# A change to a kernel

A Trainium2 kernel in raw Bass. Each change is traced through the code before it is run; then its result is given, and at the end why.

## The inputs

From the reference program:

~~~python
D_MODEL = 1024
BATCH = 1
SEQ = 256
DEPTH = 2
DEC_BATCH = 1
DEC_SEQ = 256
PAST_LEN = 128
N_MIXERS = 2
N_A_LAYERS = (DEPTH + 1) // 2
N_B_LAYERS = DEPTH // 2
N_HEADS = 4
HEAD_DIM = D_MODEL // N_HEADS
CHUNK = 128
N_GATE_COLS = 4 * N_HEADS
M_INIT = -1e30
HEAD_NORM_EPS = 1e-6
CONV_W = 3
N_EXPERTS = 16
N_GROUPS = 4
EXPERTS_PER_GROUP = N_EXPERTS // N_GROUPS
TOP_K = 2
D_EXPERT = 256
LN_EPS = 1e-5
ALPHA = (2.0 * DEPTH) ** 0.25
BETA = (8.0 * DEPTH) ** -0.25
kernel_name = "hybrid_mlstm_shortconv_grouped_moe_encoder"
F32 = jnp.float32
_drawn_inputs = setup_inputs
def setup_inputs(seed: int = 0) -> dict:
    key = jax.random.key(seed)
    ks = jax.random.split(key, 20)
    d = D_MODEL
    i_bias = _normal(ks[5], (N_A_LAYERS, 2, N_HEADS), 0.1)
    f_bias = jnp.linspace(3.0, 6.0, N_HEADS, dtype=F32)[None, None, :] + _normal(ks[6], (N_A_LAYERS, 2, N_HEADS), 0.1)
    b_gate = jnp.stack([i_bias, f_bias], axis=2).reshape(N_A_LAYERS, N_GATE_COLS)
    return {
        "x_prompt": _normal(ks[0], (BATCH, SEQ, d), 1.0),
        "x_sample": _normal(ks[1], (DEC_BATCH, DEC_SEQ, d), 1.0),
        "router_w": _normal(ks[2], (d, N_EXPERTS), d ** -0.5),
        "router_b": _normal(ks[3], (N_EXPERTS,), 0.01),
        "mlstm_w_in": _normal(ks[4], (N_A_LAYERS, d, 4 * d + N_GATE_COLS), d ** -0.5),
        "mlstm_b_gate": b_gate,
        "mlstm_norm_g": 1.0 + _normal(ks[7], (N_A_LAYERS, d), 0.02),
        "mlstm_w_out": _normal(ks[8], (N_A_LAYERS, d, d), BETA * d ** -0.5),
        "conv_w_in": _normal(ks[9], (N_B_LAYERS, d, 3 * d), d ** -0.5),
        "conv_w": _normal(ks[10], (N_B_LAYERS, CONV_W, d), CONV_W ** -0.5),
        "conv_w_out": _normal(ks[11], (N_B_LAYERS, d, d), BETA * d ** -0.5),
        "ln1_g": 1.0 + _normal(ks[12], (DEPTH, d), 0.02),
        "ln1_b": _normal(ks[13], (DEPTH, d), 0.02),
        "moe_w_gu": _normal(ks[14], (DEPTH, N_EXPERTS, d, 2 * D_EXPERT), d ** -0.5),
        "moe_w_down": _normal(ks[15], (DEPTH, N_EXPERTS, D_EXPERT, d), BETA * D_EXPERT ** -0.5),
        "ln2_g": 1.0 + _normal(ks[16], (DEPTH, d), 0.02),
        "ln2_b": _normal(ks[17], (DEPTH, d), 0.02),
    }
def setup_inputs(seed=0):
    import zlib
    import numpy as np
    out = dict(_drawn_inputs(seed))
    spreads = {}
    factors = {}
    for name, (base, spread) in spreads.items():
        noise = np.random.default_rng([zlib.crc32(name.encode()), seed]).standard_normal(out[name].shape)
        drawn = base * np.exp(spread * noise) if base else spread * noise
        out[name] = __import__('jax').numpy.asarray(drawn.astype(out[name].dtype))
    for name, factor in factors.items():
        out[name] = (out[name] * factor).astype(out[name].dtype)
    return out
~~~

## The kernel

This version passes the check below. Parts that the changes do not touch are left out, as marked.

~~~python
from contextlib import ExitStack
import concourse.bass as bass
from concourse import mybir
ALU = mybir.AluOpType
ACT = mybir.ActivationFunctionType
AX = mybir.AxisListType
F32 = mybir.dt.float32
F32R = mybir.dt.float32r
I32 = mybir.dt.int32
U32 = mybir.dt.uint32
P = 128
NO_ROW = 2048.0
# ... lines 13 to 15 left out
        self.engine, self.sem, self.n, self.turn = engine, sem, 0, 0
# ... lines 17 to 19 left out
    def wait(self, but=0):
        self.engine.wait_ge(self.sem, self.turn + self.n - but)
    def loop(self, turn, per_turn):
        self.turn, self.before, self.per_turn = turn * per_turn, self.n, per_turn
# ... lines 24 to 26 left out
def trunk(nc, gate_cols, router_cols, x_prompt, x_sample, router_w, router_b, mlstm_w_in, mlstm_b_gate, mlstm_norm_g, mlstm_w_out,
          conv_w_in, conv_w, conv_w_out, ln1_g, ln1_b, moe_w_gu, moe_w_down, ln2_g, ln2_b,
          y_prompt, y_sample, PLACES=P):
    S = x_prompt.shape[1]
    D = x_prompt.shape[2]
    T = 2 * S
    NT = T // P
    KC = D // P
# ... lines 35 to 38 left out
    HD = D // NH
# ... lines 40 to 45 left out
    assert (S, D, NT, KC, NH, HD, FE) == (256, 1024, 4, 8, 4, 256, 256)
# ... lines 47 to 53 left out
    before = []
# ... lines 55 to 60 left out
    with ctx:
# ... lines 62 to 70 left out
        ln_g = sb("ln_g", [P, D])
        ln_b = sb("ln_b", [P, D])
# ... lines 73 to 75 left out
        earlier = sb("earlier", [P, P], F32R)
# ... lines 77 to 88 left out
        eps_ln = sb("eps_ln", [P, 1])
# ... lines 90 to 97 left out
        mean_var = sb("mean_var", [P, NT, 2])
        std = sb("std", [P, NT])
# ... lines 100 to 122 left out
        ps = ctx.enter_context(nc.psum_tensor("ps", [P, 8, 512], F32))
        x_dram = [nc.dram_tensor(f"x_of_experts_{n}", (T, D), F32, kind="Internal").ap() for n in range(2)]
        m_dram = nc.dram_tensor("running_maxima", (NH, 2 * T), F32, kind="Internal").ap()
        y_dram = [nc.dram_tensor(f"expert_out_{n}", (2 * T, D), F32, kind="Internal").ap() for n in range(2)]
        def raw(slot):
            return arena[:, slot * UNIT:(slot + 1) * UNIT]
# ... lines 129 to 173 left out
        y_back = [raw(slot).rearrange("p (k d) -> p k d", k=2) for slot in (8, 9, 10, 11)]
# ... lines 175 to 179 left out
        zeros = ln_b[:, 2 * S:D]
# ... lines 181 to 225 left out
        s_stat = sem("norm_stats_ready")
        s_std = sem("norm_std_ready")
# ... lines 228 to 251 left out
        s_ysum = sem("results_summed")
# ... lines 253 to 282 left out
        s_dve = sem("vector_steps")
# ... lines 284 to 300 left out
        def wait_x(eng, call, t):
            if t < NT - 1:
                eng.wait_ge(s_xr, (NT - 1) * call + t + 1)
            else:
                eng.wait_ge(s_xr3, call + 1)
        block = ctx.enter_context(nc.Block())
        @block.sync
        def _(sp):
# ... lines 309 to 311 left out
            def load(slot, src, k):
                sp.dma_start(raw(slot).rearrange("p (k n) -> p k n", k=k), src).then_inc(s_raw[slot], 16)
# ... lines 314 to 320 left out
            for part, half in GROUPS:
                for kh in range(2):
                    if u >= RING1:
                        sp.wait_ge(s_lo, u - RING1 + 1)
                    load(u % RING1, rows4(w_in, 4 * kh, part * D + half * CG), 4)
# ... lines 326 to 333 left out
            def stores(call, targets, source, sem):
                for t in range(NT):
                    wait_x(sp, call, t)
# ... lines 337 to 370 left out
            def late_loads(layer):
# ... lines 372 to 374 left out
                with sp.If(n > PLACES):
# ... lines 376 to 379 left out
                    for r in range(1, ROUNDS):
                        with sp.Fori(0, E) as e:
# ... lines 382 to 384 left out
                            for k in range(2):
                                sp.dma_start(raw(9 + k).rearrange("p (k n) -> p k n", k=4), rows4(gu, 4 * k, 0)
                                             ).then_inc(L["w"], 16)
                            sp.dma_start(raw(8).rearrange("p (k n) -> p k n", k=2),
# ... lines 389 to 415 left out
            order = [(cw_in, part * D + half * CG) for half in range(2) for part in (1, 2, 0)]
# ... lines 417 to 439 left out
        def _(pe):
# ... lines 441 to 510 left out
            def first_tile_sum(layer):
# ... lines 512 to 520 left out
                for half in range(2):
                    place_rows(0, half, last_hot, (last_hi, last_lo), True).then_inc(s_ysum, 1)
            def tile_sum(layer, t, halves=(0, 1)):
                pe.wait_ge(s_ax, NT * layer + t + 1)
                for half in halves:
# ... lines 526 to 529 left out
                    place_rows(t, half, last_hot, (last_hi, last_lo), True).then_inc(s_ysum, 1)
# ... lines 531 to 733 left out
            def experts(layer):
# ... lines 735 to 780 left out
                def down(e, j, turn, left):
# ... lines 782 to 787 left out
                    def part(a, w, first, last):
                        for half in range(2):
                            for k in range(2):
                                at = slice(k * D + half * CG, k * D + (half + 1) * CG)
# ... lines 792 to 836 left out
            def late_experts(layer, n):
                L = late[layer]
                with pe.If(n > PLACES):
# ... lines 840 to 843 left out
                    for r in range(1, ROUNDS):
# ... lines 845 to 850 left out
                        with pe.Fori(0, E) as e:
# ... lines 852 to 859 left out
                            for k in range(KC):
                                ins = pe.matmul(ps[:, 2, :], late_xT[:, k, :],
                                                raw(9 + k // 4)[:, (k % 4) * CG:(k % 4 + 1) * CG],
# ... lines 863 to 870 left out
                            for half in range(2):
                                for k in range(2):
                                    ins = pe.matmul(ps[:, 5 + half, :], h_T[:, 0, k, :],
                                                    raw(8)[:, k * D + half * CG:k * D + (half + 1) * CG],
# ... lines 875 to 931 left out
            tile_sum(0, 3, (1,))
            pe.wait_ge(s_lo, SPLIT_CONV + 1)
            request_remainder(0)
            request_rounded(1)
            conv_T(2)
            conv_T(3)
            request_remainder(1)
            pe.wait_ge(s_xtl, 24)
            second_request(0)
            second_request(1)
            for half in range(2):
                for g in range(3):
                    for kh in range(2):
                        if half == 0 and g == 0:
                            continue
                        pe.wait_ge(s_lo, half * 6 + (SPLIT_CONV + 2 * g + kh + 1))
                        wait = nothing
                        if kh == 0 and half == 1 and g < 2:
                            wait = lambda c, g=g: pe.wait_ge(s_hev, 4 + 4 * g + (c + 1))
                        if kh == 0 and g == 2:
                            wait = lambda c: pe.wait_ge(s_cev, half * 4 + (c + 1))
                        unit_features(kh, kh, 4 * ((3 * half + g) % 2), wait, kh == 1)
            def chunks_ready(kh, t):
                if t == 0:
                    pe.wait_ge(s_glx, 4 * (kh + 1))
                if kh == 0:
                    pe.wait_ge(s_hev, 12 + t + 1)
            out_projection(1, SPLIT_CONV + 12, chunks_ready)
            router(1)
            late_experts(1, experts(1))
            first_tile_sum(1)
            open_last(1)
            for t in range(1, NT):
                tile_sum(1, t)
        @block.scalar
        def _(act):
            def unit_hi(n, slot, loaded, parity):
                act.wait_ge(s_raw[slot], loaded)
                act.wait_ge(s_hl, n + 1)
                act.activation(w_hi[:, parity, :], raw(slot), ACT.Copy).then_inc(s_hi, 1)
            def halves_hi(stage, tiles=range(NT)):
                for t in tiles:
                    for half in range(2):
                        act.wait_ge(s_tr, 8 * stage + 2 * t + half + 1)
                        bank = 4 * half + t if stage < 3 else 2 * t + half
                        act.activation(xt_hi[:, 4 * half:4 * half + 4, t * P:(t + 1) * P],
# ... lines 978 to 985 stand in the diff
                    if t >= 2 and half == 0:
                        act.wait_ge(s_lg, NT * layer + t - 1)
                    act.activation(zT[:, t % 2, 4 * half:4 * half + 4, :],
                                   ps[:, 4 * half + t, :].rearrange("p (c s) -> p c s", c=4), ACT.Copy
                                   ).then_inc(s_za, 1)
                for t in range(NT - 1):
                    root(2 * layer, t)
                    evacuate(t, 0)
                    evacuate(t, 1)
                evacuate(3, 0)
                unit_hi(SPLIT0[layer], 0, raw_count(1 + 2 * layer, 0), 0)
                evacuate(3, 1)
                root(2 * layer, 3)
                act.activation(warm[:, layer, 0:1], eps_ln[:, :], ACT.Exp)
                act.wait_ge(s_rsoft, 2 * layer + 1)
                act.activation(r_prob, r_log, ACT.Exp).then_inc(s_rsoft, 1)
                unit_hi(SPLIT0[layer] + 1, 1, raw_count(1 + 2 * layer, 1), 1)
            halves_hi(0, range(2))
            act.wait_ge(s_par, 16)
            act.activation(gate_w_hi[:, :, :], gate_w[:, :, :], ACT.Copy).then_inc(s_act, 1)
            halves_hi(0, range(2, NT))
            for u in range(2):
                unit_hi(u, u, raw_count(0, u), u)
            act.wait_ge(s_soft, 1)
            act.activation(rows_l, rows_l, ACT.Exp).then_inc(s_soft, 1)
            act.wait_ge(s_soft, 2)
            act.activation(rows_l, rows_l, ACT.Ln, bias=1.0).then_inc(s_soft, 1)
            def evacuate(G, c):
                part, half = GROUPS[G]
                wait_bank(act, G, 2 * G + 1, c)
                bank = ps[:, c, :]
                if part == 0:
                    act.activation(qT[:, half * 4 + c, :], bank, ACT.Copy).then_inc(s_free, 1)
                elif part == 1:
                    act.activation(kT[:, half * 4 + c, :], bank, ACT.Copy, scale=HD ** -0.5).then_inc(s_free, 1)
                elif part == 2:
                    act.activation(v_ext[:, c, 2 * half:2 * half + 2, 0:HD],
                                   bank.rearrange("p (h d) -> p h d", h=2), ACT.Copy).then_inc(s_free, 1)
                else:
                    act.activation(o_sig[:, c, half * CG:(half + 1) * CG], bank, ACT.Sigmoid).then_inc(s_free, 1)
            def head_exp(i):
                act.wait_ge(s_e, i + 1)
                act.activation(exps[:, i % 2, :], exps[:, i % 2, :], ACT.Exp).then_inc(s_exp, 1)
            def forward_scale(i):
                h, b = HEADS[i]
                act.wait_ge(s_rec, i + 1)
                for it in range(2):
                    act.activation(qT[:, 2 * h + it, b * S:(b + 1) * S], ps[:, 4 + it, 0:HD], ACT.Copy,
                                   scale=den_rec[:, i, it:it + 1]).then_inc(s_fwd, 1)
            def head_root(half):
                act.wait_ge(s_hh, 4 * half + 4)
                act.activation(head_std[:, 4 * half:4 * half + 4, :], head_mv[:, 4 * half:4 * half + 4, :, 1], ACT.Sqrt,
                               bias=eps_head[:, :]).then_inc(s_hstd, 1)
# ... lines 1039 to 1070 left out
            for u in range(16):
                if u:
                    unit_hi(u + 1, (u + 1) % RING1, raw_count(0, u + 1), (u + 1) % 2)
                if u == 4:
                    act.wait_ge(s_cols, 1)
                    act.activation(exp_neg_m[:, :, :, :], cols[:, 1], ACT.Exp, scale=-1.0).then_inc(s_em, 1)
# ... lines 1077 to 1086 left out
            def residual_in_bank(t):
                return act.activation(ps[:, 2 * t:2 * t + 2, :], x_back[:, t, :].rearrange("p (b n) -> p b n", b=2),
                                      ACT.Copy, scale=ALPHA if t < 2 else 1.0)
            def residual_scaled(t):
                return act.activation(x_back[:, t, :], x_back[:, t, :], ACT.Copy, scale=ALPHA)
# ... lines 1092 to 1101 left out
            def experts(layer):
# ... lines 1103 to 1115 left out
                def down_hi(e, j, turn):
# ... lines 1117 to 1121 left out
                    act.activation(dn_hi, raw(3 * j + 2), ACT.Copy).then_inc(s_dhi, 1)
                def last_down_hi():
                    act.wait_ge(s_raw[11], raw_count(1 + 2 * layer, 11, 3))
                    act.wait_ge(s_hl, SPLIT0[layer] + 2 * E - 1 + HL_CREDIT)
                    act.activation(w_hi[:, 0, :], raw(11), ACT.Copy).then_inc(s_dhi, 1)
                def result_read(e, j):
# ... lines 1128 to 1132 left out
                    act.activation(ye[:, j % 2, :], ps[:, 5:7, :].rearrange("p b n -> p (b n)"), ACT.Copy,
                                   scale=gate_slot[:, e:e + 1]).then_inc(s_ye, 1)
                def near_result_hi():
                    act.wait_ge(s_dn, E - 2 + (c0 + 1))
                    for half in range(2):
                        act.activation(near_hi[:, 2 * half:2 * half + 2, :],
                                       ps[:, 5 + half, :].rearrange("p (c n) -> p c n", c=2), ACT.Copy,
                                       scale=gate_slot[:, E - 2:E - 1]).then_inc(s_lhi, 1)
                def last_result_hi():
                    act.wait_ge(s_dn, E - 1 + (c0 + 1))
                    for half in range(2):
                        act.activation(last_hi[:, 2 * half:2 * half + 2, :],
                                       ps[:, 5 + half, :].rearrange("p (c n) -> p c n", c=2), ACT.Copy,
                                       scale=gate_slot[:, E - 1:E]).then_inc(s_lhi, 1)
# ... lines 1147 to 1169 left out
                act.activation(warm[:, layer, 1:2], eps_ln[:, :], ACT.Silu)
                gathered_hi(0, 0)
                units(1, 1, 0, 0)
                gathered_hi(1, 1)
                silu(0, 0)
                units(1, 1, 0, 1)
                down_hi(0, 0, 0)
                for e in range(E - 1):
                    step(e, e % 4, e // 4, E - e)
                act.wait_ge(s_routed, layer + 1)
                n = act.value_load(most[0:1, 0:1], min_val=0, max_val=T)
                residual_scaled(3).then_inc(s_xs, 1)
                step(E - 1, 3, 3, 1)
                return n
            def late_experts(layer, n):
                L = late[layer]
                with act.If(n > PLACES):
                    act.wait_ge(s_sca[0], scattered[0] * (layer + 1))
                    for r in range(1, ROUNDS):
                        with act.Fori(0, E) as e:
                            n = e + ((r - 1) * E + 1)
                            act.wait_ge(L["tr"], n)
                            act.activation(late_xT.rearrange("p c s -> p (c s)"),
                                           ps[:, 0:2, :].rearrange("p b n -> p (b n)"), ACT.Copy).then_inc(L["xt"], 1)
                            act.wait_ge(L["gu"], n)
                            act.activation(silu_g[:, 0, :], ps[:, 2, 0:FE], ACT.Silu).then_inc(L["silu"], 1)
                            act.wait_ge(L["htr"], n)
                            act.activation(h_T[:, 0].rearrange("p k s -> p (k s)"), ps[:, 4, 0:2 * P], ACT.Copy
                                           ).then_inc(L["ht"], 1)
                            act.wait_ge(L["dn"], n)
                            act.activation(ye[:, 0, :], ps[:, 5:7, :].rearrange("p b n -> p (b n)"), ACT.Copy,
                                           scale=gate_cur[:, 0:1]).then_inc(L["ye"], 1)
                            act.wait_ge(L["sca"], n * 16)
                    act.wait_ge(L["tr"], E * (ROUNDS - 1) + 1)
                    for t in range(2):
                        residual_in_bank(t).then_inc(L["xt"], 1)
                    act.wait_ge(L["y"], 16 * 5)
                    for t in range(2, NT):
                        residual_scaled(t).then_inc(L["xt"], 1)
                    act.wait_ge(L["ys"], 3)
            late_experts(0, experts(0))
            act.activation(warm[:, 0, 2:3], eps_ln[:, :], ACT.Sqrt)
            root(1, 0)
            last_residuals(0)
            root(1, 1)
            halves_hi(3, (0,))
# ... lines 1216 to 1223 stand in the diff
            def g_hi(c):
                act.activation(xt_hi[:, c, :], g_T[:, c, :], ACT.Copy).then_inc(s_ghx, 1)
            for half in range(2):
                conv_hi(6 * half + 2)
                conv_hi(6 * half + 3)
                for c in range(4):
                    wait_bank(act, half * 3 + 10, half * 6 + (SPLIT_CONV + 1), c)
                    act.activation(c_T[:, c, :], ps[:, 4 * half + c, :], ACT.Copy).then_inc(s_cev, 1)
                conv_hi(6 * half + 4)
                conv_hi(6 * half + 5)
                conv_hi(6 * half + 6)
                if half == 0:
                    conv_hi(7)
            act.wait_ge(s_hev, 12)
            act.wait_ge(s_hl, SPLIT_CONV + 11 + HL_CREDIT)
            for c in range(4):
                g_hi(c)
            act.wait_ge(s_hl, SPLIT_CONV + 12 + HL_CREDIT)
            for c in range(4, KC):
                act.wait_ge(s_hev, 16 + c - 3)
                g_hi(c)
            for n in (13, 14, 15):
                unit_hi(SPLIT_CONV + n, n % RING2, raw_count(2, n), n % 2)
            mixer_norm(1)
            late_experts(1, experts(1))
# ... lines 1249 to 1256 stand in the diff
            def do(ins):
                step_done(ins)
                step_done.wait()
            def unit_lo(n, slot, parity):
                dve.wait_ge(s_hi, n + 1)
                dve.tensor_tensor(w_lo[:, parity, :], raw(slot), w_hi[:, parity, :].bitcast(F32), ALU.subtract
                                  ).then_inc(s_lo, 1)
            def half_lo(stage, t):
                for half in range(2):
                    dve.wait_ge(s_xth, 8 * min(stage, 2) + 2 * t + half + 1)
                    hb = xt_hi[:, 4 * half:4 * half + 4, t * P:(t + 1) * P]
                    bank = 4 * half + t if stage < 3 else 2 * t + half
                    dve.tensor_tensor(xt_lo[:, 4 * half:4 * half + 4, t * P:(t + 1) * P],
                                      ps[:, bank, :].rearrange("p (c s) -> p c s", c=4),
                                      hb.bitcast(F32), ALU.subtract).then_inc(s_xtl, 1)
            def expert_norm(call):
                layer = call // 2
                def halves(a):
                    return a.rearrange("p (b n) -> p b n", b=2)
                def total(t):
                    return ps[:, 2 * t:2 * t + 2, :]
                def stat(t):
                    for hf in range(2):
                        dve.wait_ge(s_ysum, 2 * NT * layer + 2 * t + hf + 1)
                        step_done(dve.bn_stats(stats[:, t, hf, :], total(t)[:, hf, :]))
                    step_done.wait()
                    dve.bn_aggr(mean_var[:, t, :], stats[:, t, :, :].rearrange("p a b -> p (a b)")
                                ).then_inc(s_stat, 1)
# ... lines 1285 to 1294 stand in the diff
                                             in1=ln_b[:, :], op0=ALU.mult, op1=ALU.add
                                             ).then_inc(s_xr if t < NT - 1 else s_xr3, 1)
                stat(0)
                scale_and_shift(0)
                stat(1)
                scale_and_shift(1)
                if call == 1:
                    half_lo(3, 0)
# ... lines 1303 to 1309 stand in the diff
                    half_lo(3, 3)
                    dve.wait_ge(s_plo, 2)
                    dve.engine_nop().then_inc(s_lo, 1)
            dve.engine_nop().then_inc(s_hl, HL_CREDIT)
            dve.engine_nop().then_inc(s_free, BANK_CREDIT)
            dve.engine_nop().then_inc(s_hev, 4)
            dve.memset(v_ext[:, :, :, HD:VW], 1.0).then_inc(s_dve, 1)
            step_done.n += 1
            half_lo(0, 0)
            half_lo(0, 1)
            dve.wait_ge(s_act, 1)
            dve.tensor_tensor(gate_w_lo[:, :, :], gate_w[:, :, :], gate_w_hi[:, :, :].bitcast(F32), ALU.subtract
                              ).then_inc(s_small, 1)
            half_lo(0, 2)
            half_lo(0, 3)
            for u in range(2):
                unit_lo(u, u, u)
            dve.wait_ge(s_gmm, 1)
            dve.wait_ge(s_gbl, 16)
            dve.tensor_scalar(gates_T, ps[0:16, 4, :], gate_b[:, :], None, ALU.add).then_inc(s_gb, 1)
            dve.wait_ge(s_rows, 64)
            dve.scalar_tensor_tensor(out=rows_l, in0=rows_f, scalar=-1.0, in1=rows_f, op0=ALU.mult, op1=ALU.min
                                     ).then_inc(s_soft, 1)
            dve.wait_ge(s_soft, 3)
            do(dve.scalar_tensor_tensor(out=rows_f, in0=rows_f, scalar=0.0, in1=rows_l, op0=ALU.min,
                                        op1=ALU.subtract))
            unit_lo(2, 2, 0)
            def along(rows, r, b):
                part = rows[:, r, b * S:(b + 1) * S]
                return part[:, ::-1] if r else part
            for r in range(2):
                for b in range(2):
                    step_done(dve.tensor_tensor_scan(along(rows_c, r, b), along(rows_f, r, b), along(rows_f, r, b),
                                                     0.0, ALU.add, ALU.bypass))
            step_done.wait()
            do(dve.tensor_tensor(rows_a, rows_i, rows_c, ALU.subtract))
            for r in range(2):
                for b in range(2):
                    step_done(dve.tensor_tensor_scan(along(rows_m, r, b), along(rows_a, r, b), along(rows_a, r, b),
                                                     NEG, ALU.max, ALU.bypass))
            step_done.wait()
            do(dve.tensor_tensor(rows_i, rows_c, rows_m, ALU.add))
            dve.tensor_scalar(rows_l, rows_m, -1.0, None, ALU.mult).then_inc(s_rowsd, 1)
            spread = ps[:, 6, 0:4 * E].rearrange("p (n e) -> p n e", n=4)
            def router_weights():
                dve.wait_ge(s_nct, 1)
                dve.tensor_copy(norm_cols[:, :, :].rearrange("p n c -> p (n c)"), ps[:, 7, 0:4 * KC]
# ... lines 1357 to 1359 left out
                do(dve.tensor_tensor(rout_gb, rout_w[:, :, :].unsqueeze(1).to_broadcast([P, 4, KC, E]),
                                     norm_cols[:, :, :].unsqueeze(3).to_broadcast([P, 4, KC, E]), ALU.mult))
                dve.tensor_reduce(rout_sums[:, :, :], rout_gb.rearrange("p n c e -> p n e c"), AX.X, ALU.add
                                  ).then_inc(s_rsum, 1)
            def router_weights_centred():
                dve.wait_ge(s_nct, 2)
                for n in range(2):
                    dve.scalar_tensor_tensor(out=rout_c[:, n, :, :],
                                             in0=spread[:, n, :].unsqueeze(1).to_broadcast([P, KC, E]),
                                             scalar=-1.0 / D, in1=rout_gb[:, n, :, :], op0=ALU.mult, op1=ALU.add)
                dve.tensor_tensor(rout_const[:, :, :], spread[:, 2:4, :],
                                  rout_b[:, :].unsqueeze(1).to_broadcast([P, 2, E]), ALU.add).then_inc(s_rc, 1)
            def head_exponents(i):
# ... lines 1373 to 1381 left out
                for out, most_of, col, mask in (
# ... lines 1383 to 1386 left out
                    ins = dve.scalar_tensor_tensor(out=out, in0=most_of, scalar=col, in1=mask, op0=ALU.add,
                                                   op1=ALU.min)
                ins.then_inc(s_e, 1)
            def head_weights(i):
# ... lines 1391 to 1395 left out
                for at, n, sc in ((0, 256, 0), (256, 128, 384), (384, 128, 0), (512, 256, 256)):
                    ins = dve.tensor_tensor(w[:, at:at + n], s[:, sc:sc + n], x[:, at:at + n], ALU.mult)
                ins.then_inc(s_p, 1)
            def head_out(i):
# ... lines 1400 to 1404 left out
                do(dve.scalar_tensor_tensor(out=den_rt, in0=d, scalar=-1.0,
                                            in1=exp_neg_m[:, :, 2 * b:2 * b + 2, h], op0=ALU.mult, op1=ALU.max))
# ... lines 1407 to 1410 left out
                for it in range(2):
                    dve.wait_ge(s_fwd, 2 * i + it + 1)
                    ins = dve.scalar_tensor_tensor(out=out[it], in0=ps[:, 6 + it, 0:HD],
                                                   scalar=den_rec[:, i, 2 + it:3 + it], in1=out[it],
                                                   op0=ALU.mult, op1=ALU.add)
# ... lines 1416 to 1424 left out
            def half_out(half, t):
# ... lines 1426 to 1430 left out
                for n in range(2):
                    h, i = 2 * half + n, 4 * half + 2 * b + n
                    part = qT[:, 2 * h + it, b * S:(b + 1) * S]
                    step_done(dve.tensor_scalar(part, part, head_mv[:, i, it, 0:1], head_rstd[:, i, it:it + 1],
                                                ALU.subtract, ALU.mult))
# ... lines 1436 to 1438 left out
                dve.tensor_tensor(o, o, qT[:, 4 * half + it:4 * half + 4:2, b * S:(b + 1) * S], ALU.mult
                                  ).then_inc(s_y, 1)
            def heads_lo(half, t):
                dve.wait_ge(s_xth, 8 + NT * half + t + 1)
                hb = xt_hi[:, 4 * half:4 * half + 4, t * P:(t + 1) * P]
                dve.tensor_tensor(xt_lo[:, 4 * half:4 * half + 4, t * P:(t + 1) * P],
                                  ps[:, 4 + t, :].rearrange("p (c s) -> p c s", c=4), hb.bitcast(F32), ALU.subtract
# ... lines 1446 to 1460 left out
                        head_weights(4 + i)
                        if i < 3:
                            head_exponents(5 + i)
                    if i < 4 and step == 2:
                        head_out(4 + i)
                if c == 1:
                    unit_lo(u + 1, (u + 1) % RING1, (u + 1) % 2)
                if u == 14:
                    half_out(0, c)
                if u == 15 and c in (1, 2):
                    heads_lo(0, 2 * c - 2)
                    heads_lo(0, 2 * c - 1)
            for u in range(2, 16):
                if u == 6:
                    head_exponents(0)
                for c in range(4):
                    beside_input(u, c)
                if u == 2:
                    router_weights()
                if u == 3:
                    router_weights_centred()
                    dve.wait_ge(s_nct, 3)
                    dve.tensor_copy(cols[:, :, :, :, :].rearrange("p a r t h -> p (a r t h)"), ps[:, 5, 0:64]
                                    ).then_inc(s_cols, 1)
                    dve.wait_ge(s_cols, 1)
            for t in range(NT):
                half_out(1, t)
            heads_lo(1, 0)
            heads_lo(1, 1)
            unit_lo(17, 17 % RING1, 1)
            heads_lo(1, 2)
            heads_lo(1, 3)
            def mixer_norm(layer, group, unit, slots):
                call = 2 * layer
                def summed(t, half):
                    wait_bank(dve, group + half, unit + 2 * half + 1, t)
                    if call == 0 and half == 0:
                        dve.wait_ge(s_res, 16 * NT)
                    part = z[:, t, half * CG:(half + 1) * CG]
                    dve.scalar_tensor_tensor(out=part, in0=part, scalar=ALPHA, in1=ps[:, 4 * half + t, :],
                                             op0=ALU.mult, op1=ALU.add).then_inc(s_sum, 1)
                    dve.wait_ge(s_sum, 2 * NT * layer + NT * half + t + 1)
                    step_done(dve.bn_stats(stats[:, t, half, :], part))
                def centred(t):
                    step_done.wait()
                    dve.bn_aggr(mean_var[:, t, :], stats[:, t, :, :].rearrange("p a b -> p (a b)")
# ... lines 1507 to 1513 stand in the diff
                    do(dve.reciprocal(rstd[:, t:t + 1], std[:, t:t + 1]))
                def scaled(t):
                    dve.scalar_tensor_tensor(out=zn[:, t, :], in0=zn[:, t, :], scalar=rstd[:, t:t + 1],
                                             in1=ln_b[:, :], op0=ALU.mult, op1=ALU.add
                                             ).then_inc(s_xr if t < NT - 1 else s_xr3, 1)
                unit_lo(unit + 2, slots[0], 0)
                for t in range(NT):
                    summed(t, 0)
                unit_lo(unit + 3, slots[1], 1)
                for t in range(NT):
                    summed(t, 1)
                    centred(t)
                    scaled(t)
                wide = lambda a, n: a.unsqueeze(2).to_broadcast(list(a.shape) + [n])
                per_token = lambda a: a.rearrange("p (t e) -> p t e", t=NT)
                dve.wait_ge(s_lg, NT * (layer + 1))
                do(dve.tensor_tensor(per_token(r_log), ps[:, 0:NT, 0:E], wide(rstd[:, :], E), ALU.mult))
                do(dve.tensor_tensor(per_token(r_log), per_token(r_log),
                                     rout_const[:, layer, :].unsqueeze(1).to_broadcast([P, NT, E]), ALU.add))
                do(dve.tensor_reduce(r_one[:, :], per_token(r_log), AX.X, ALU.max))
                dve.tensor_tensor(per_token(r_log), per_token(r_log), wide(r_one[:, :], E), ALU.subtract
                                  ).then_inc(s_rsoft, 1)
            def by_expert(out, of_token):
                shape = [P, 2 * NT, E, 2]
                return dve.tensor_tensor(
                    out[:, :, :, :],
                    top[:, :, :, :].rearrange("p k t e -> p (k t) e").unsqueeze(3).to_broadcast(shape),
                    of_token[:, :, :, :].rearrange("p k t c -> p (k t) c").bitcast(F32).unsqueeze(2).to_broadcast(
                        shape), ALU.mult)
            def choose(layer):
                wide = lambda a, n: a.unsqueeze(2).to_broadcast(list(a.shape) + [n])
                groups = lambda a: a.rearrange("p (g e) -> p g e", e=GE)
                in_order = group_first[:, :].unsqueeze(1).to_broadcast([P, NT * NG, GE])
                dve.wait_ge(s_rsoft, 2 * layer + 2)
                g = groups(r_prob)
                step_done(dve.tensor_tensor(r_big, g[:, :, 0:2], g[:, :, 2:4], ALU.max))
                step_done(dve.tensor_tensor(r_small, g[:, :, 0:2], g[:, :, 2:4], ALU.min))
                step_done.wait(but=1)
                step_done(dve.tensor_tensor(r_first, r_big[:, :, 0], r_big[:, :, 1], ALU.max))
                step_done(dve.tensor_tensor(r_middle, r_big[:, :, 0], r_big[:, :, 1], ALU.min))
                step_done.wait(but=2)
                step_done(dve.tensor_tensor(r_low, r_small[:, :, 0], r_small[:, :, 1], ALU.max))
                step_done.wait(but=2)
                step_done(dve.tensor_tensor(groups(r_key), g, wide(r_first, GE), ALU.is_equal))
                step_done.wait(but=1)
                step_done(dve.tensor_tensor(r_second, r_middle, r_low, ALU.max))
                step_done.wait(but=1)
                step_done(dve.tensor_tensor(groups(r_key), groups(r_key), in_order, ALU.mult))
                step_done.wait(but=1)
                step_done(dve.tensor_tensor(r_score, r_first, r_second, ALU.add))
# ... lines 1564 to 1574 left out
                step_done(dve.scalar_tensor_tensor(out=r_log, in0=r_tops[:, 0, :], scalar=-4.0, in1=r_prob,
                                                   op0=ALU.mult, op1=ALU.add))
                step_done.wait(but=1)
                step_done(dve.tensor_tensor(r_gkey.rearrange("p (t g) -> p t g", t=NT),
                                            r_gkey.rearrange("p (t g) -> p t g", t=NT),
                                            group_first[:, :].unsqueeze(1).to_broadcast([P, NT, NG]), ALU.mult))
# ... lines 1581 to 1585 left out
                step_done(dve.tensor_tensor(groups(r_key), groups(r_key), in_order, ALU.mult))
# ... lines 1587 to 1593 left out
                step_done(dve.tensor_tensor(r_gated[:, 0, :], r_first, r_group, ALU.mult))
                step_done(dve.tensor_tensor(r_gated[:, 1, :], r_second, r_group, ALU.mult))
# ... lines 1596 to 1598 left out
                step_done(dve.tensor_reduce(top_value[:, :, :].rearrange("p k t -> p (k t)"),
                                            r_gated.rearrange("p k (t g) -> p (k t) g", t=NT), AX.X, ALU.add))
                step_done.wait(but=1)
                for k in range(2):
                    step_done(dve.tensor_tensor(groups(top[:, k].rearrange("p t e -> p (t e)")),
                                                groups(r_tops[:, k, :]), wide(r_group, GE), ALU.mult))
                step_done.wait()
                dve.tensor_tensor(chosen, top[:, 0], top[:, 1], ALU.add).then_inc(s_chosen, 1)
# ... lines 1607 to 1609 left out
                step_done(dve.scalar_tensor_tensor(out=r_rank, in0=rank, scalar=1.0,
                                                   in1=top[:, :, :, :].rearrange("p k t e -> p k (t e)"),
                                                   op0=ALU.add, op1=ALU.mult))
                step_done.wait()
                do(dve.tensor_reduce(place[:, :, :].rearrange("p k t -> p (k t)"),
                                     r_rank.rearrange("p k (t e) -> p (k t) e", t=NT), AX.X, ALU.add))
# ... lines 1616 to 1622 left out
                dve.tensor_scalar(rows_of[:, :, :], ps[:, 7, 0:2 * E].rearrange("p (e c) -> p e c", c=2), NO_ROW,
                                  None, ALU.add).then_inc(s_ix, 1)
                step_done(dve.tensor_copy(last_token[:, :], ps[:, 7, 2 * (E - 2):2 * E:2]))
                do(dve.tensor_tensor(r_one[:, :], top_value[:, 0, :], top_value[:, 1, :], ALU.add))
                do(dve.reciprocal(r_one[:, :], r_one[:, :]))
                do(dve.tensor_tensor(gate_of[:, :, :], top_value[:, :, :],
                                     r_one[:, :].unsqueeze(1).to_broadcast([P, 2, NT]), ALU.mult))
                do(dve.tensor_copy(shares[:, :, :, 0], gate_of[:, :, :]))
                do(dve.tensor_tensor(shares[:, :, :, 1], gate_of[:, :, :], shares[:, :, :, 0].bitcast(F32),
                                     ALU.subtract))
                by_expert(gates, shares).then_inc(s_gv, 1)
                dve.wait_ge(s_rmm, 3 * layer + 3)
                dve.tensor_reduce(gate_slot[:, :], ps[:, 7, 2 * E:4 * E].rearrange("p (e c) -> p e c", c=2), AX.X,
                                  ALU.add).then_inc(s_gs, 1)
            def experts(layer):
                c0 = E * layer
                def gathered_lo(e, j):
                    dve.wait_ge(s_ghi, e + (c0 + 1))
                    dve.tensor_tensor(xe_lo[:, j % 2, :, :], ps[:, 0:2, :].rearrange("p b (c s) -> p (b c) s", c=4),
                                      xe_hi[:, j % 2, :, :].bitcast(F32), ALU.subtract).then_inc(s_glo, 1)
                def hidden(e, j):
# ... lines 1644 to 1646 left out
                    dve.tensor_tensor(h_tok[:, j % 2, :], ps[:, 2 + j % 2, FE:2 * FE], silu_g[:, j % 2, :], ALU.mult
# ... lines 1648 to 1650 left out
                def down_lo(e, j):
                    dve.wait_ge(s_dhi, e + (c0 + 1))
                    hi, lo = (dn_hi, dn_lo) if e < E - 1 else (w_hi[:, 0, :], w_lo[:, 0, :])
                    dve.tensor_tensor(lo, raw(3 * j + 2), hi.bitcast(F32), ALU.subtract).then_inc(s_dlo, 1)
                def hidden_lo(e):
                    dve.wait_ge(s_ht, e + (c0 + 1))
                    dve.tensor_tensor(h_lo[:, :, :].rearrange("p k s -> p (k s)"), ps[:, 4, 0:2 * P],
                                      h_hi[:, :, :].rearrange("p k s -> p (k s)").bitcast(F32), ALU.subtract
# ... lines 1659 to 1676 left out
                def token_rows(hot, n):
                    for t in range(NT):
                        ins = dve.tensor_scalar(hot[t], lane_no[:, :], P * t - 1 - NO_ROW, last_token[:, n:n + 1],
                                                ALU.add, ALU.is_equal)
                    ins.then_inc(s_lhot, 1)
                def result_lo(n, half, hi, lo):
                    at = slice(2 * half, 2 * half + 2)
                    dve.wait_ge(s_lhi, 4 * layer + 2 * n + half + 1)
                    dve.scalar_tensor_tensor(out=lo[:, at, :], in0=ps[:, 5 + half, :].rearrange("p (c n) -> p c n", c=2),
                                             scalar=gate_slot[:, E - 2 + n:E - 1 + n], in1=hi[:, at, :].bitcast(F32),
                                             op0=ALU.mult, op1=ALU.subtract).then_inc(s_llo, 1)
# ... lines 1688 to 1716 left out
            def add_results():
                return dve.tensor_tensor(y_back[0][:, 0, :], y_back[0][:, 0, :], y_back[0][:, 1, :], ALU.add)
            def late_experts(layer, n):
                L = late[layer]
                with dve.If(n > PLACES):
# ... lines 1722 to 1726 left out
                    for r in range(1, ROUNDS):
                        for m in range(2 * NT):
                            ins = dve.tensor_scalar(late_hot[m], place_no[:, :], float(r * PLACES),
                                                    place[:, m // NT, m % NT:m % NT + 1], ALU.add, ALU.is_equal)
                        ins.then_inc(L["oh"], 1)
                        dve.wait_ge(L["gm"], r)
                        dve.tensor_scalar(rows_of[:, :, :], ps[:, 7, 0:2 * E].rearrange("p (e c) -> p e c", c=2),
                                          NO_ROW, None, ALU.add).then_inc(L["tab"], 1)
                        dve.tensor_reduce(gate_slot[:, :], ps[:, 7, 2 * E:4 * E].rearrange("p (e c) -> p e c", c=2),
                                          AX.X, ALU.add).then_inc(L["tab"], 1)
                        dve.wait_ge(L["tab"], 2 * r)
                        with dve.Fori(0, E) as e:
# ... lines 1739 to 1742 left out
                            dve.tensor_tensor(h_tok[:, 0, :], ps[:, 2, FE:2 * FE], silu_g[:, 0, :], ALU.mult
# ... lines 1744 to 1754 left out
            def g_lo(c):
                dve.wait_ge(s_ghx, c + 1)
                dve.tensor_tensor(xt_lo[:, c, :], g_T[:, c, :], xt_hi[:, c, :].bitcast(F32), ALU.subtract
                                  ).then_inc(s_glx, 1)
            for half in range(2):
# ... lines 1760 to 1762 left out
                for c in range(4):
                    wait_bank(dve, group + 1, half * 6 + (SPLIT_CONV + 3), c)
                    dve.wait_ge(s_cev, half * 4 + (c + 1))
                    dve.tensor_tensor(u_T[:, c, :], ps[:, 4 * (1 - half) + c, :], c_T[:, c, :], ALU.mult
                                      ).then_inc(s_hev, 1)
                dve.wait_ge(s_hev, half * 8 + 8)
                for c in range(4):
# ... lines 1770 to 1772 left out
                    do(dve.tensor_scalar(o2, u2, tap(1), None, ALU.mult))
                    do(dve.scalar_tensor_tensor(out=o2[:, :, 1:S], in0=u2[:, :, 0:S - 1], scalar=tap(0),
                                                in1=o2[:, :, 1:S], op0=ALU.mult, op1=ALU.add))
                    do(dve.scalar_tensor_tensor(out=o2[:, :, 0:S - 1], in0=u2[:, :, 1:S], scalar=tap(2),
                                                in1=o2[:, :, 0:S - 1], op0=ALU.mult, op1=ALU.add))
# ... lines 1778 to 1781 left out
                for c in range(4):
                    wait_bank(dve, group + 2, half * 6 + (SPLIT_CONV + 5), c)
                    dve.tensor_tensor(g_T[:, 4 * half + c, :], ps[:, 4 * half + c, :], conv_T[:, c, :], ALU.mult
# ... lines 1785 to 1796 left out
        def _(pool):
# ... lines 1798 to 1800 left out
            def spread(row):
                return row.rearrange("(o n) -> o n", o=1).to_broadcast([P, D])
# ... lines 1803 to 1812 left out
            done(pool.memset(eps_ln[:, :], LN_EPS))
# ... lines 1814 to 1828 left out
            for k in range(2):
                done(pool.tensor_copy(facts[:, k, :, 0], token_no[:, :]))
                done(pool.tensor_scalar(facts[:, k, :, 1], token_no[:, :], float(T * k), None, ALU.add))
# ... lines 1832 to 1850 left out
            for layer in range(2):
                rows = y_dram[layer].rearrange("(p q) (b c) -> p (q b) c", p=P, c=D - 2 * S)
                for at in range(0, 16, 4):
                    pool.dma_start(rows[:, at:at + 4, :], zeros.unsqueeze(1).to_broadcast([P, 4, D - 2 * S])
# ... lines 1855 to 1863 left out
            for half in range(2):
                for t in range(NT):
                    pool.wait_ge(s_free, BANK_CREDIT + 24 + NT * half + t + 1)
                    o = o_sig[:, t, half * CG:(half + 1) * CG]
                    pool.tensor_tensor(o, o, ln_g[:, half * CG:(half + 1) * CG], ALU.mult).then_inc(s_og, 1)
            pool.wait_ge(s_og, 2 * NT)
            def norm_weights(call, g, b):
                pool.dma_start(ln_g[:, :], spread(g)).then_inc(s_lnp, 16)
                pool.dma_start(ln_b[:, :], spread(b)).then_inc(s_lnp, 16)
            def norm_end(call):
                for t in (NT - 2, NT - 1):
                    wait_x(pool, call, t)
            def conv_taps():
                pool.dma_start(conv_rows, conv_w[0].rearrange("w (c p) -> (w c) p", p=P)).then_inc(s_cwl, 16)
            def experts(layer):
# ... lines 1879 to 1907 left out
                def add_results(t):
                    return pool.tensor_tensor(y_back[t][:, 0, :], y_back[t][:, 0, :], y_back[t][:, 1, :], ALU.add)
                def results_onto_residual(k, t):
                    row = k * T + t * P
                    return pool.dma_start(x_back[:, t, :], target[row:row + P, :], accum_op=ALU.add)
# ... lines 1913 to 1956 left out
            def conv_remainder(half):
                at = slice(1024 * half, 1024 * (half + 1))
                pool.tensor_tensor(w_lo[:, 1, at], raw(1)[:, at], w_hi[:, 1, at].bitcast(F32), ALU.subtract
# ... lines 1960 to 1969 left out
            pool.wait_ge(s_ysum, 2 * NT)
# ... lines 1971 to 1977 left out
def kernel(**inputs):
# ... lines 1979 to 1990 left out
    D = inputs["router_w"].shape[0]
    small = {"gate_cols": inputs["mlstm_w_in"][0][:, 4 * D:], "router_cols": inputs["router_w"]}
    rows = []
    for name, a in small.items():
        a = np.ascontiguousarray(a.reshape(D // P, P, a.shape[1]).transpose(1, 0, 2))
# ... lines 1996 to 2000 left out
~~~

## The check

Each version is built for the chip and then run in the instruction-level simulator with its race detector on. The run must end, and the outputs must be finite and agree with the reference within bounds. A version can fail by a data race, a semaphore race, a deadlock, NaN or inf, wrong values, a read of memory that it has not written, or a refusal by the build. The simulator fills memory that was never written with NaN and refuses most reads of bytes that still belong to an earlier tile.

## Change 1, to the kernel above

~~~diff
--- before.py
+++ after.py
@@ -978,8 +978,21 @@
                                        ps[:, bank, :].rearrange("p (c s) -> p c s", c=4),
                                        ACT.Copy).then_inc(s_xth, 1)
             def root(call, t):
-                act.wait_ge(s_stat, NT * call + t + 1)
+                act.wait_ge(s_stat, NT * call + 2 * (call // 2) + t + 1)
                 act.activation(std[:, t:t + 1], mean_var[:, t, 1:2], ACT.Sqrt, bias=eps_ln[:, :]).then_inc(s_std, 1)
+            def tile_stats(call, t):
+                layer, n = call // 2, NT * call + 2 * (call // 2) + 2 * t - 2
+                total = ps[:, 2 * t:2 * t + 2, :]
+                unread = raw(8 + t).rearrange("p (a b n) -> p a b n", a=2, b=2)
+                act.wait_ge(s_ysum, 2 * NT * layer + 2 * t + 2)
+                act.activation(unread[:, 0], total, ACT.Identity, scale=-1.0 / D, accum_out=mean_var[:, t, 0:1]
+                               ).then_inc(s_stat, 1)
+                act.wait_ge(s_stat, n + 1)
+                act.activation(unread[:, 1], total, ACT.Square, bias=mean_var[:, t, 0:1], accum_out=mean_var[:, t, 1:2]
+                               ).then_inc(s_stat, 1)
+                act.wait_ge(s_stat, n + 2)
+                act.activation(std[:, t:t + 1], mean_var[:, t, 1:2], ACT.Sqrt, scale=1.0 / D, bias=eps_ln[:, :]
+                               ).then_inc(s_std, 1)
             def mixer_norm(layer):
                 def evacuate(t, half):
                     act.wait_ge(s_tr, 8 * (2 + 2 * layer) + 2 * t + half + 1)
@@ -1216,8 +1229,8 @@
             unit_hi(SPLIT_CONV, 0, raw_count(2, 0), 0)
             halves_hi(3, (1,))
             unit_hi(SPLIT_CONV + 1, 1, raw_count(2, 1), 1)
-            root(1, 2)
-            root(1, 3)
+            tile_stats(1, 2)
+            tile_stats(1, 3)
             halves_hi(3, (2, 3))
             def conv_hi(u):
                 unit_hi(SPLIT_CONV + u, u % RING2, raw_count(2, u), u % 2)
@@ -1249,8 +1262,9 @@
             act.activation(warm[:, 1, 2:3], eps_ln[:, :], ACT.Sqrt)
             root(3, 0)
             last_residuals(1)
-            for t in range(1, NT):
-                root(3, t)
+            root(3, 1)
+            for t in range(2, NT):
+                tile_stats(3, t)
         @block.vector
         def _(dve):
             step_done = Steps(dve, s_dve)
@@ -1285,10 +1299,10 @@
                 def scale_and_shift(t):
                     if t == 0:
                         dve.wait_ge(s_lnp, 16 + 32 * (call + 1))
-                    dve.wait_ge(s_stat, NT * call + t + 1)
+                    dve.wait_ge(s_stat, NT * call + 2 * layer + (t + 1 if t < 2 else 2 * t))
                     step_done(dve.scalar_tensor_tensor(out=halves(z[:, t, :]), in0=total(t),
                                                        scalar=mean_var[:, t, 0:1], in1=halves(ln_g[:, :]),
-                                                       op0=ALU.subtract, op1=ALU.mult))
+                                                       op0=ALU.subtract if t < 2 else ALU.add, op1=ALU.mult))
                     dve.wait_ge(s_std, NT * call + t + 1)
                     do(dve.reciprocal(rstd[:, t:t + 1], std[:, t:t + 1]))
                     dve.scalar_tensor_tensor(out=z[:, t, :], in0=z[:, t, :], scalar=rstd[:, t:t + 1],
@@ -1303,7 +1317,6 @@
                     half_lo(3, 1)
                     unit_lo(SPLIT_CONV, 0, 0)
                 for t in range(2, NT):
-                    stat(t)
                     scale_and_shift(t)
                 if call == 1:
                     half_lo(3, 2)
@@ -1507,7 +1520,7 @@
                                 ).then_inc(s_stat, 1)
                     if t == 0:
                         dve.wait_ge(s_lnp, 16 + 32 * (call + 1))
-                    dve.wait_ge(s_stat, NT * call + t + 1)
+                    dve.wait_ge(s_stat, NT * call + 2 * (call // 2) + t + 1)
                     step_done(dve.scalar_tensor_tensor(out=zn[:, t, :], in0=z[:, t, :], scalar=mean_var[:, t, 0:1],
                                                        in1=ln_g[:, :], op0=ALU.subtract, op1=ALU.mult))
                     dve.wait_ge(s_std, NT * call + t + 1)
~~~

### Trace

1. Hunks in order.
   - Hunk 1: `root` gains `2 * (call // 2)` in its `s_stat` wait. A new scalar function `tile_stats(call, t)` reads PSUM banks 2t and 2t+1, dumps into `raw(8 + t)`, writes `mean_var` and `std`, waits on `s_ysum`, and increments `s_stat` twice and `s_std` once.
   - Hunk 2: `root(1, 2)` and `root(1, 3)` become `tile_stats`.
   - Hunk 3: `root(3, 2)` and `root(3, 3)` become `tile_stats`.
   - Hunk 4: the vector `scale_and_shift` wait changes, and its first op becomes `ALU.add` for t ≥ 2.
   - Hunk 5: vector `stat(2)` and `stat(3)` disappear for calls 1 and 3.
   - Hunk 6: the mixer's `s_stat` wait gains the same offset.

2. Do the `s_stat` totals agree? Call 0 (mixer, vector) adds 4, giving 4. Call 1 adds 1+1 from vector `stat(0)` and `stat(1)`, then 2+2 from ScalarE, giving 10. Call 2 adds 4, giving 14, and call 3 adds 6, giving 20. The base `NT * call + 2 * (call // 2)` is 0, 4, 10 and 14 for the four calls, which matches each starting total. In `scale_and_shift`, `layer = call // 2`, so its base is the same.

3. Waits of call 1 with numbers.
   - `root(1, 0)` waits for 5 and `root(1, 1)` for 6.
   - `tile_stats(1, 2)` has n = 4 + 4 - 2 = 6. Its Identity makes 7 and the wait is 7; its Square makes 8 and the wait is 8.
   - `tile_stats(1, 3)` has n = 8 and waits for 9 and 10.
   - The vector engine waits for 5, 6, then 4 + 2·2 = 8 and 4 + 6 = 10.
   - For call 3 the values are 15, 16, then 17 and 18, then 19 and 20, with vector waits 18 and 20.

   Every wait meets the step that it names.

4. Two engines now increment `s_stat`. Can a wait be met by the wrong mix? ScalarE's first own increment follows `root(·, 1)`, which waits for base + 2, so both vector increments have landed. In call 3 the new order is `root(3, 0)`, `last_residuals(1)`, `root(3, 1)`, then the loop, so the same holds. The vector engine increments again only in call 2, after its wait for 10 in call 1. The two engines' increments never overlap. `s_std` still takes four per call in tile order, all from ScalarE, and the waits `NT * call + t + 1` fit.

5. Arithmetic. Identity with `scale=-1.0 / D` summed over 2·512 = 1024 columns leaves -mean in `mean_var[:, t, 0:1]`. Square with that as bias sums (x - mean)² into column 1. Sqrt with `scale=1.0 / D` and bias eps gives sqrt(var + eps), as `root` does from an aggregated variance. The vector op adds -mean for t ≥ 2 and subtracts mean for t < 2: `ALU.subtract if t < 2 else ALU.add`. The sign fits in both cases. The mixer calls still use `bn_aggr` for all four tiles and keep subtract.

6. Same-engine hazards on ScalarE. Square reads the bias written by the preceding Identity; `act.wait_ge(s_stat, n + 1)` stands between. Sqrt reads column 1 after the wait for n + 2. The accumulator output belongs to the same call that carries the increment. Operands: PSUM input of 1024 fp32 per partition is inside ScalarE's 4K limit, the output is fp32 in SBUF, and the bias is a [P, 1] SBUF column. `total` is [P, 2, 512]; `raw(10)` holds 4·512 = 2048 values by the load's `k=4` view, so `unread[:, 0]` is also [P, 2, 512]. The shapes match.

7. PSUM. The Trainium skill's PSUM page makes any two engines on one bank and quadrant at once an error. For t = 2, banks 4 and 5 are read after `s_ysum` ≥ 6, which is both halves of tile 2; PE may still be writing 6 and 7, which are other banks. For t = 3 the wait is 8. The vector engine reads banks 4 and 5 only after `s_stat` ≥ 8, when both ScalarE reads have completed. The removed `dve.wait_ge(s_ysum, …)` left with `stat`, but the order PE, ScalarE, vector now runs through `s_stat`. In layer 1 the waits are 14 and 16, inside its eight increments.

8. Does dropping `stat` lose a `step_done.wait()` that something needs? Inside `scale_and_shift`, `do(dve.reciprocal(...))` waits for every step, including the first `scalar_tensor_tensor`, before the second one reads `z` and `rstd`. `std` and `mean_var` come through the `s_std` and `s_stat` waits. Nothing is left uncovered.

9. Can the new direction of dependence deadlock? Before `tile_stats(1, 2)` ScalarE needs `halves_hi(3, (0,))` and `(1,)`, which follow transposes of x tiles 0 and 1, and `unit_hi(SPLIT_CONV + 1, …)`. The vector engine finishes tiles 0 and 1, `half_lo(3, 0)`, `half_lo(3, 1)` and `unit_lo(SPLIT_CONV, 0, 0)` before it blocks on ScalarE. The old `root(1, 2)` sat in this same place and also waited on the vector engine, so ScalarE now waits on less. PE issues `tile_sum(0, 3, (1,))` ahead of its wait for `SPLIT_CONV + 1`, so `s_ysum` 8 does not hang on later conversion. In call 3, `last_residuals(1)` still precedes the sums' waits. No cycle appears.

10. Old readers of the small tiles: `mean_var[:, 2:4]` and `std[:, 2:4]` were last read by the vector engine and `root` in the mixer call, long before `x` reached the experts whose sums raise `s_ysum`. The overwrite is ordered.

11. Is `raw(8 + t)`, so slots 10 and 11, free? They are `y_back[2]` and `y_back[3]`. PE's sum of tile t starts after `pe.wait_ge(s_ax, NT * layer + t + 1)`, and the dump starts after that sum's completion. Another possible user is a load from the sync queue: convolution units use `u % RING2`, and layer 1's expert weights come back to slot 11 by `raw_count(1 + 2 * layer, 11, 3)`. `RING2`, the guards of those loads and the arena's other names are left out. Printed buffers of the convolution stage (`c_T`, `u_T`, `g_T`) are written after these steps: by ScalarE after its `s_stat` wait, and by the vector engine after its own wait for 10. For layer 1 no printed later load touches the slots. This place stays the only open one.

12. Weighing. Counts, signs, banks and engine order all close on printed lines. The riskiest new access is the dump into slots 10 and 11; `act.wait_ge(s_ysum, 2 * NT * layer + 2 * t + 2)` puts it after PE's sum of that tile, while an early weight load into those slots could still make a data race. A pass is the likelier forecast, with a data race as the second choice.

Verdict before the run: it passes the check (chance of passing: 77 in 100).

### Result

The version passed the check. It also gave the right result on a Trainium2 chip.

## Why change 1 passed

A near version failed with a data race:

~~~text
PsumBankConflict: PSUM bank conflict (core 0): Activation READ(ps) and the earlier DVE READ(ps) both use PSUM bank 4, partitions 0-31, and nothing orders them: the earlier instruction is DVE instruction #437 and engine Activation is only synchronized with DVE instructions through #431.
[cut]
~~~

From that version to this one:

~~~diff
--- before.py
+++ after.py
@@ -1300,5 +1300,5 @@
                     if t == 0:
                         dve.wait_ge(s_lnp, 16 + 32 * (call + 1))
-                    dve.wait_ge(s_stat, NT * call + 2 * layer + (t + 1 if t < 2 else 2 * t - 1))
+                    dve.wait_ge(s_stat, NT * call + 2 * layer + (t + 1 if t < 2 else 2 * t))
                     step_done(dve.scalar_tensor_tensor(out=halves(z[:, t, :]), in0=total(t),
                                                        scalar=mean_var[:, t, 0:1], in1=halves(ln_g[:, :]),
~~~

The easiest place to break is the vector engine's first read of a tile that ScalarE now measures. For t = 2 and 3, `tile_stats` reads banks 2t and 2t+1 twice, once with Identity and once with Square, and each read adds one to `s_stat`. The vector `scalar_tensor_tensor` needs only the mean, which Identity delivers, yet it reads the same banks.

In call 1 with t = 2, Identity brings `s_stat` to 7 and Square to 8. The wait with `2 * t` asks for 4 + 0 + 4 = 8, so both ScalarE reads are complete first. For t = 3 it asks for 10.

The near version's `2 * t - 1` asks for 7. That covers the mean but leaves Square free to read bank 4 beside the vector read. The message reports exactly an Activation READ and a DVE READ of bank 4 with nothing ordering them. The pair is likely Square and that `scalar_tensor_tensor` at t = 2, since the message gives only the DVE id #437 and no opcode.

The deciding rule is in the message and in the Trainium skill's PSUM page: two engines on one bank and quadrant at once conflict, reads against reads included. The two agree. The near version on a chip: not run.

The trace in hindsight. The step that decided it is 7: the vector engine reads banks 4 and 5 "only after `s_stat` ≥ 8, when both ScalarE reads have completed". Step 3 supplies the 7 and 8 that make this true, and both recount correctly, as do the call totals 4, 10, 14 and 20. No count here is false. Step 9's "before it blocks on ScalarE" is too broad: the vector engine already waits for ScalarE inside that earlier work, through `s_std`, `s_xth` and `s_hi`. Those waits are met by ScalarE steps ahead of `tile_stats(1, 2)`, so its conclusion stands.

Step 12 ranked the dump into slots 10 and 11 as riskiest; the near run failed on the `s_stat` wait that step 7 had closed. Step 11 rested on left-out lines (the arena's names, `RING2`, the load guards). The pass, on the simulator and on a chip, shows no fault there in those runs, and the printed lines still do not prove it.

To carry over. When statistics of a PSUM tile move to another engine that reads the tile more than once, check that the next engine's wait covers the last of those reads, not merely the one that produces its operand.
